# A change to a kernel

A Trainium2 kernel in Tile. Each change is traced through the code before it is run; then its result is given, and at the end why.

## The inputs

From the reference program:

~~~python
D_MODEL = 1024
BATCH = 1
SEQ = 256
DEPTH = 2
HEAD_DIM = 64
GDN_WIDTH = 3 * D_MODEL // 8
CONV_WIDTH = D_MODEL // 4
FOX_WIDTH = D_MODEL - GDN_WIDTH - CONV_WIDTH
MIX_WIDTH = GDN_WIDTH + CONV_WIDTH + FOX_WIDTH
GDN_HEADS = GDN_WIDTH // HEAD_DIM
FOX_HEADS = FOX_WIDTH // HEAD_DIM
GDN_SHORT_CONV = 4
GDN_CHUNK = 64
CONV_KERNEL = 31
FOX_BLOCK = 128
FFN_DENSE = ((8 * D_MODEL // 3 + 127) // 128) * 128
N_EXPERTS = 8
TOP_K = 2
FFN_EXPERT = 7 * D_MODEL // 2
MOE_BLOCK = 128
N_DENSE = (DEPTH + 1) // 2
N_MOE = DEPTH // 2
DEEPNORM_ALPHA = (2 * DEPTH) ** 0.25
DEEPNORM_BETA = (8 * DEPTH) ** -0.25
LN_EPS = 1e-5
NORM_EPS = 1e-6
IN_SIZES = (GDN_WIDTH, GDN_WIDTH, GDN_WIDTH, GDN_HEADS, GDN_HEADS, GDN_WIDTH,
            2 * CONV_WIDTH,
            FOX_WIDTH, FOX_WIDTH, FOX_WIDTH, FOX_HEADS)
IN_COLS = sum(IN_SIZES)
CHUNK = 64
WINDOW = 128
WIN_CHUNKS = WINDOW // CHUNK
BAND = (WIN_CHUNKS + 1) * CHUNK
ATTN_WIDTH = D_MODEL // 2
LRU_WIDTH = D_MODEL
def setup_inputs(seed=0):
    out = dict(first_inputs(seed))
    for name, value in second_inputs(seed + 1).items():
        if name != "x":
            out[name + "_2"] = value
    return out
def setup_inputs(seed=0):
    import zlib
    import numpy as np
    out = dict(_drawn_inputs(seed))
    spreads = {}
    factors = {'gdn_norm_w': 3.478,
     'cnv_dw_b': 3.565,
     'cnv_ln_g': 3.551,
     'cnv_ln_b': 7.442,
     'gate_bias_2': 3.543,
     'attn_sinks_2': 23.894,
     'lru_ba_2': 8.0,
     'lru_bx_2': 4.388,
     'mem_norm_2': 8.0,
     'conv_b_2': 2.873,
     'ffn2_norm_2': 4.315}
    for name, (base, spread) in spreads.items():
        noise = np.random.default_rng([zlib.crc32(name.encode()), seed]).standard_normal(out[name].shape)
        drawn = base * np.exp(spread * noise) if base else spread * noise
        out[name] = jnp.asarray(drawn.astype(out[name].dtype))
    for name, factor in factors.items():
        out[name] = (out[name] * factor).astype(out[name].dtype)
    return out
~~~

## The kernel

This version passes the check below. Parts that the changes do not touch are left out, as marked.

~~~python
import math
from itertools import chain
from contextlib import ExitStack
import numpy as np
import concourse.bass as bass
import concourse.tile as tile
from concourse import mybir
F32 = mybir.dt.float32
F32R = mybir.dt.float32r
BF16 = mybir.dt.bfloat16
I32 = mybir.dt.int32
AF = mybir.ActivationFunctionType
# ... lines 13 to 15 left out
T = 256
D = 1024
KD = 8
# ... lines 19 to 21 left out
NE = 8
ALPHA = 4.0 ** 0.25
CH = 2048
NEG = -1.0e30
LEVELS = (16, 32)
def _consts():
    p = np.arange(128)
    j, c = p[:, None], p[None, :]
    same = (j // 64) == (c // 64)
# ... lines 31 to 36 left out
    out["mL"] = np.where((c < j) & same, 0.0, NEG)
    out["mA"] = np.where((j <= c) & same, 0.0, NEG)
    out["mC"] = np.where(c <= j, 0.0, NEG)
# ... lines 40 to 55 left out
    d0 = np.where(k0 // 64 <= q0 // 64, np.abs(q0 - k0), 1.0e30)
    q1, k1 = p[:, None] + 128, np.arange(256)[None, :]
    ok = (k1 // 64 <= q1 // 64) & (k1 // 64 >= q1 // 64 - 2)
    d1 = np.where(ok, np.abs(q1 - k1), 1.0e30)
# ... lines 60 to 68 left out
    for k in order:
        v = np.asarray(out[k], np.float32)
        offs[k] = (o, v.shape[1])
        arrs.append(v)
# ... lines 73 to 77 left out
MASKS = ("mL", "mA", "mC") + tuple(f"M{b}" for b in LEVELS) + tuple(f"M_same{b}" for b in LEVELS + (64,))
# ... lines 79 to 89 left out
        cols[f"cdw{l}"] = g("cnv_dw_w")[l].reshape(31, 2, 128).transpose(2, 1, 0).reshape(128, 62)
        for n in ("cnv_dw_b", "cnv_ln_g", "cnv_ln_b", "ln_mix_g", "ln_mix_b", "ln_ffn_g", "ln_ffn_b"):
            cols[f"{n}{l}"] = _cols(g(n)[l])
        z6 = np.zeros(6, np.float32)
        rows[f"sbias{l}"] = np.concatenate([g("gdn_dt_bias")[l], z6, g("fox_f_bias")[l]])
        rows[f"alog{l}"] = np.concatenate([g("gdn_a_log")[l], z6, z6])
        for n in ("ffn1_norm", "mix_norm", "gate_bias", "conv_b", "lru_ba", "lru_bx", "lru_lambda",
                  "mem_norm", "ffn2_norm"):
            cols[f"{n}_2{l}"] = _cols(g(n + "_2")[l])
        cols[f"cw2{l}"] = g("conv_w_2")[l].reshape(4, 8, 128).transpose(2, 1, 0).reshape(128, 32)
        rows[f"sinks{l}"] = g("attn_sinks_2")[l]
    cols["final_norm"] = _cols(g("final_norm_2"))
    rows["sgn"] = np.concatenate([np.ones(6), -np.ones(12)]).astype(np.float32)
    return cols, rows
def _pack(d, axis):
    offs, arrs, o = {}, [], 0
    for k, v in d.items():
        n = v.shape[-1]
        offs[k] = (o, n)
        arrs.append(v)
        o += n
    return offs, np.ascontiguousarray(np.concatenate(arrs, axis))
_SHAPES = {
    'mix_scale': (2, 1024), 'gdn_conv_w': (2, 4, 1152), 'gdn_a_log': (2, 6), 'gdn_dt_bias': (2, 6),
    'gdn_norm_w': (2, 64), 'cnv_dw_w': (2, 31, 256), 'cnv_dw_b': (2, 256), 'cnv_ln_g': (2, 256),
    'cnv_ln_b': (2, 256), 'fox_f_bias': (2, 6), 'ln_mix_g': (2, 1024), 'ln_mix_b': (2, 1024),
    'ln_ffn_g': (2, 1024), 'ln_ffn_b': (2, 1024), 'ffn1_norm_2': (2, 1024), 'mix_norm_2': (2, 1024),
    'gate_bias_2': (2, 3072), 'attn_sinks_2': (2, 8), 'conv_w_2': (2, 4, 1024), 'conv_b_2': (2, 1024),
    'lru_ba_2': (2, 1024), 'lru_bx_2': (2, 1024), 'lru_lambda_2': (2, 1024), 'mem_norm_2': (2, 1024),
    'ffn2_norm_2': (2, 1024), 'final_norm_2': (1024,),
}
_z = {k: np.zeros(s, np.float32) for k, s in _SHAPES.items()}
_c, _r = _params(_z)
P_OFF, _pa = _pack(_c, 1)
R_OFF, _ra = _pack(_r, 0)
P_N, R_N = _pa.shape[1], _ra.shape[0]
SMALL = {
    'x': (128, KD, T), 'mem': (128, KD, T), 'cst': C_ARR.shape, 'pc': (128, P_N), 'pr': (1, R_N),
    'wrt': (128, KD, NE), 'lru': (2, 2, 128, 8, 64),
}
STREAM = {
    's1': 2 * D * 3218 + 2 * D * D + 3 * D * FF,
    'sm': NE * 3 * D * FE,
    's2': 2 * (D * 6400 + 512 * D + D * D + 512 * D + D * D + D * D + 6 * D * FF),
}
RAW = 4
NG2 = 12
CS = 1024
# ... lines 138 to 144 stand in the diff
FILL = dict(s='c'*4,g='c'*7)
# ... lines 146 to 155 stand in the diff
QPERM = [0, 4, 1, 5, 2, 6, 3, 7]
class K:
    def __init__(self, tc, nc, a, ctx):
# ... lines 159 to 164 stand in the diff
        self.wp = ep(name="wp", bufs=1)
        dram = ep(name="dram", bufs=1, space=bass.MemoryType.DRAM)
        self.kv = [dram.tile([128, KD, T], F32, name=f"kv{l}") for l in range(2)]
        self.kvdone, self.later = [[], []], []
        self.pm = ep(name="pm", bufs=1, space=PSUM)
        self.ph = None
        self.spare = ()
        self.more, self.nraw, self.apart, self.early = 0, 0, False, []
        self.lazy, self.nlazy, self.pin, self.free = None, 0, False, 0
    def act(self, out, in_, func, bias=0.0, scale=1.0, **kw):
        if func == AF.Copy:
            return self.nc.scalar.activation(out, in_, func, scale=scale, **kw)
        return self.nc.scalar.activation(out, in_, func, bias=bias, scale=scale, **kw)
    def tt(self, out, a, b, op):
        return self.nc.vector.tensor_tensor(out=out, in0=a, in1=b, op=op)
    def ts(self, out, a, s1, op0, s2=None, op1=None):
        if op1 is None:
            return self.nc.vector.tensor_scalar(out=out, in0=a, scalar1=s1, scalar2=None, op0=op0)
        return self.nc.vector.tensor_scalar(out=out, in0=a, scalar1=s1, scalar2=s2, op0=op0, op1=op1)
    def stt(self, out, a, s, b, op0, op1):
        return self.nc.vector.scalar_tensor_tensor(out=out, in0=a, scalar=s, in1=b, op0=op0, op1=op1)
    def mm(self, out, l, r, start, stop, **kw):
        return self.nc.tensor.matmul(out, lhsT=l, rhs=r, start=start, stop=stop, skip_group_check=True, **kw)
    def mm3(self, out, lp, rp, start, stop):
        (lh, ll), (rh, rl) = lp, rp
        self.mm(out, lh, rh, start, False)
        self.mm(out, lh, rl, False, False)
        self.mm(out, ll, rh, False, stop)
    def tr(self, out, in_):
        n = in_.shape[0]
        return self.nc.tensor.transpose(out, in_, self.c("ident")[:n, :n])
    def split(self, h, l, src, scale=None):
        if scale is None:
            return (self.act(h, src, AF.Copy),
                    self.tt(l, src, h.bitcast(F32), ALU.subtract))
        return (self.act(h, src, AF.Copy, scale=scale),
                self.stt(l, src, scale, h.bitcast(F32), ALU.mult, ALU.subtract))
    def c(self, n):
        o, w = C_OFF[n]
        return self.cst[:, o:o + w]
    def p(self, n, i=None):
        o, w = P_OFF[n]
        return self.pc[:, o:o + w] if i is None else self.pc[:, o + i:o + i + 1]
    def r(self, n):
        o, w = R_OFF[n]
        return self.pr[:, o:o + w]
    def setup(self):
# ... lines 212 to 215 left out
        self.wrt = self.base.tile([128, KD, NE], F32, name="wrt")
        self.ready, self.done, self.once = 0, False, False
    def setup2(self):
# ... lines 219 to 222 left out
        if self.ready == 1:
            ld(out=self.pc, in_=a['pc'])
            self.gch = []
            for l in range(2):
                t = self.base.tile([128, 36], F32, name=f"gch{l}")
                keep(self.ts(t, self.p(f"gcw{l}"), 0.5, ALU.mult))
                self.gch.append(t)
# ... lines 230 to 243 left out
    def setup3(self):
# ... lines 245 to 259 left out
        for l in range(2):
            t = w(f"cdwh{l}", 62)
            keep(self.ts(t, self.p(f"cdw{l}"), 0.5, ALU.mult))
            self.cdw.append(t)
            t = w(f"gnm{l}", 3)
            keep(self.ts(t, self.p(f"mix_scale{l}")[:, 0:3], self.p(f"gnw{l}"), ALU.mult))
            self.gnm.append(t)
            for n in self.hb:
                t = w(f"{n}{l}", P_OFF[f"{n}_2{l}"][1])
                keep(self.ts(t, self.p(f"{n}_2{l}"), 0.5, ALU.mult))
                self.hb[n].append(t)
        self.lam, self.lspt = lam, sp
        self.lsp = [sp[:, l * KD:l * KD + KD] for l in range(2)]
        for l in range(2):
            self.negA.append(w(f"negA{l}", 18))
    def run_pieces(self, st, pieces, pre=None, whole=False):
        i = 0
        while i < len(pieces):
            n, j = 0, i
            while j < len(pieces) and n + pieces[j][4] <= (FIRST if pre and not i else CH):
                n += pieces[j][4]
                j += 1
            if i or not pre:
                got, raw = self.early.pop(0) if self.early else (pieces[i:j], None)
                assert got == pieces[i:j]
                raw = raw or self.load_chunk(st, pieces[i:j], n)
            else:
                raw = pre
            o = 0
            while whole and i < j:
                w = pieces[i][4]
                yield pieces[i], raw[:, o:o + w]
                o += w
                i += 1
            while i < j:
                w, m = 0, i
                while m < j and w + pieces[m][4] <= CS:
                    w += pieces[m][4]
                    m += 1
                hi = self.wp.tile([128, CS], F32R, name="hi", tag="hi", bufs=NHL)
                lo = self.wp.tile([128, CS], F32R, name="lo", tag="lo", bufs=NHL)
                two = (self.act(hi[:, :w], raw[:, o:o + w], AF.Copy),
                       self.tt(lo[:, :w], raw[:, o:o + w], hi[:, :w].bitcast(F32), ALU.subtract))
                self.free -= 1
                if self.pin and self.free < 0:
                    for inst in two:
                        self.tc.keep_in_program_order(inst)
                o += w
                w = 0
                for q in pieces[i:m]:
                    yield q, (hi[:, w:w + q[4]], lo[:, w:w + q[4]])
                    w += q[4]
                i = m
    def preload(self, st, pieces, m):
        i = 0
        for _ in range(m):
            n, j = 0, i
            while j < len(pieces) and n + pieces[j][4] <= CH:
                n += pieces[j][4]
                j += 1
            self.early.append((pieces[i:j], self.load_chunk(st, pieces[i:j], n)))
            i = j
    def raw(self):
        if self.more and self.apart:
            return self.ph.tile([128, CH], F32, name="raw2", tag="raw2", bufs=self.more)
        if self.more:
            i = self.nraw
            self.nraw += 1
            if SPOS <= i < SPOS + len(self.spare):
                return self.ph.tile([128, CH], F32, name="raw3", tag=self.spare[i - SPOS], bufs=2)
            i -= len(self.spare) if i >= SPOS else 0
            if i % (RAW + self.more) < self.more:
# ... lines 332 to 340 stand in the diff
        return raw
    def bank(self, tag="mm", shape=(2, 256), dt=F32):
        return self.pm.tile([128] + list(shape), dt, name="ps_" + tag, tag=tag, bufs=PSB[tag])
    def sb(self, shape, name, dt=F32, bufs=1):
        return self.ph.tile([128] + list(shape), dt, name=name, tag=name, bufs=bufs)
    def projS(self, *args, **kw):
        for _ in self.projG(*args, **kw):
            pass
    def projG(self, st, groups, K_, rhs, evict, korder=None, hook=None, pre=None, pin=False, whole=None):
        order = korder or list(range(K_))
        pieces = self.pieces(groups, order)
        it = self.run_pieces(st, pieces, pre, whole is not None)
        i0, m = 0, 0
        self.pin, self.free = self.lazy is not None, FREE
        for g in groups:
            banks = [self.bank('mm' if j < PSB['mm'] else 'fx') for j in range((len(g) + 1) // 2)]
            for n, k in enumerate(order):
                for j in range(len(g)):
                    if pin:
                        self.pin, self.free = m % (CS // 128) == 0, 0
                    _, lp = next(it)
                    if pin:
                        self.pin = False
                    m += 1
                    if whole is not None:
                        self.mm(banks[j // 2][:, j % 2], lp, whole[:, k], (n == 0 and (j % 2 == 0)), (n == K_ - 1))
                        if m % 4 == 0 and (n, j) != (K_ - 1, len(g) - 1):
                            yield
                        continue
                    if j == 0:
                        rp = rhs(k)
                    self.mm3(banks[j // 2][:, j % 2], lp, rp, start=(n == 0 and (j % 2 == 0)), stop=(n == K_ - 1))
                    if m % (CS // 128) == 0 and (n, j) != (K_ - 1, len(g) - 1):
                        yield
            if not pin:
                self.pin, self.lazy = False, None
            self.mem_evict()
            if hook:
                hook()
            for j in range(0, len(g), 2):
                n = min(2, len(g) - j)
                evict(i0 + j, n, banks[j // 2][:, :n])
            i0 += len(g)
            yield
    def pieces(self, groups, order):
        return [(n, ix, k * 128, c0, 128) for g in groups for k in order for (n, ix, c0) in g]
    def projM(self, *args, **kw):
        for _ in self.projMG(*args, **kw):
            pass
    def projMG(self, st, name, idx, col0, w, K_, lhs, evict, tag="mm", pin=False, whole=None):
        pieces = [(name, idx, k * 128, col0, w) for k in range(K_)]
        it = self.run_pieces(st, pieces, None, whole is not None)
        banks = [self.bank(tag, shape=(512,)) for _ in range(2)]
        for k in range(K_):
            lh, ll = lhs(k) if whole is None else (None, None)
            new = k % (CS // w) == 0
            if new and k:
                yield
            if pin:
                self.pin, self.free = new, 0
            _, rp = next(it)
            if pin:
                self.pin = False
            for t in range(2):
                s = slice(t * 128, t * 128 + 128)
                if whole is not None:
# ... lines 407 to 411 left out
        yield
    def stats(self, n, mean, late_=LATE, st=None):
        st = self.bank("st", shape=(2, 2)) if st is None else st
# ... lines 415 to 418 left out
        def add(c, z):
            late, last = c >= max(1, n - late_), c == n - 1
            whole = last and not late
            if mean:
# ... lines 423 to 428 left out
                else:
                    acc = keep.get('za')
                    if acc is None:
                        acc = keep['za'] = self.base.tile([128, T], F32, name="sz", tag="sz", bufs=1)
                    self.tt(acc, keep['z'], z, ALU.add)
                    keep['z'] = acc
                    if whole:
                        mms(0, acc, True, True)
# ... lines 437 to 451 left out
    def rstd(self, var, name, o=None):
        if o is None:
# ... lines 454 to 474 left out
    def rms_finish(self, st, n=D, out=None):
# ... lines 476 to 482 left out
        R = out[0] if out else self.small([T], "R", bufs=2)
# ... lines 484 to 499 left out
        return self.tc.tile_pool(name="phase", bufs=1)
    def ffn(self, st, n1, n3, n2, idx, evict, rms=None, mid=None, mid2=None):
        box = {}
        h = self.ph.tile([128, KF, T], F32R, name="ffh", tag="ffh", bufs=1)
        l = self.ph.tile([128, KF, T], F32R, name="ffl", tag="ffl", bufs=1)
        def ev(i, n, ps):
            f = i // 2
            R = box.get('R')
            if R is not None:
# ... lines 509 to 516 left out
        def rhs(k):
            pair = self.xhl(k)
            if rms and k == KD - 1 and not box:
                box['R'] = rms()
# ... lines 521 to 538 left out
        st, add = self.stats(KD, True)
# ... lines 540 to 549 left out
        st, add = self.stats(KD, False) if gain else (None, None)
# ... lines 551 to 562 left out
    def ffn_block1(self, l):
        with self.phase() as self.ph:
            z, st, ev = self.resid_ln()
            self.ffn('s1', 'ffn_w1', 'ffn_w3', 'ffn_w2', l, ev, mid=self.mem_stats,
                     mid2=(lambda: self.mem_load('b2')) if UNITS['b2'] else None)
            b = self.ln_finish(st, D, 1e-5)
            self.ln_apply(z, b, f"ln_ffn_g{l}", f"ln_ffn_b{l}")
            self.mem_units('b2')
    def resid_rms(self, scale, gain):
        z = self.new_x("z")
        st, add = self.stats(KD, False)
# ... lines 574 to 583 left out
    def softmax_T(self, segs, sink=None, scale=1.0):
        ns = len(segs)
        m = self.small([2], "fmx", bufs=4)
        sm = self.small([2], "fsum", bufs=4)
        pp = self.ph.tile([128, 2, T], F32, name="fp", tag="fp", bufs=2)
        for j, (s, n) in enumerate(segs):
            self.nc.vector.tensor_reduce(out=m[:, j:j + 1], in_=s, axis=AX.X, op=ALU.max, negate=sink is None)
        if sink is not None:
# ... lines 592 to 596 left out
        if sink is not None:
            es = self.small([2], "fes", bufs=4)
            self.act(es[:, :ns], m[:, :ns], AF.Exp, bias=sink)
            self.tt(sm[:, :ns], sm[:, :ns], es[:, :ns], ALU.add)
# ... lines 601 to 608 left out
        sT = self.ph.tile([128, 4, 128], F32, name="fpT", tag="fpT", bufs=3)
        self.act(sT[:, :i], pt[:, :i], AF.Copy)
        out, i = [], 0
        for s, n in segs:
            out.append(sT[:, i:i + n // 128])
            i += n // 128
        return out
    def mixer1(self, l, first=False):
        with self.phase() as self.ph:
            self._mixer1(l, first)
    def _mixer1(self, l, first):
# ... lines 620 to 622 left out
        n0 = dict(q=0, k=384, v=768, gate=1164, ga=1548, gb=1804, fq=2060, fk=2444, fv=2828)
        cols = lambda n, m: [(W, l, n0[n] + i * 128) for i in range(m)]
        qkv = [self.g2("qkv") for _ in range(3)]
        fb = self.new_x("fb")
        gl, fq, fk = fb[:, 0:2], fb[:, 2:5], fb[:, 5:8]
# ... lines 628 to 630 left out
        def ev_qkv(first):
            def ev(i0, n, ps):
                for j in range(n):
# ... lines 634 to 636 left out
                    raw, acc = self.tmp("craw"), self.tmp("cacc")
                    self.act(raw, ps[:, j], AF.Copy)
                    self.act(acc, ps[:, j], AF.Copy, scale=w(0))
                    for s in (1, 2, 3):
                        self.stt(acc[:, s:], raw[:, :T - s], w(s), acc[:, s:], ALU.mult, ALU.add)
                    th = self.tmp("cth")
                    self.act(th, acc, AF.Tanh)
                    self.stt(qkv[m][:, i], th, 1.0, acc, ALU.add, ALU.mult)
                    if not first:
                        fill(FILL.get(f"e{i0 + j}", ''))
# ... lines 647 to 682 left out
        rest = cols('fq', 3) + cols('fk', 3) + cols('gate', 3)
        cl = [cols('v', 3)[:2], cols('v', 3)[2:], cols('gb', 2), cols('ga', 2)] + [rest[i:i + PG] for i in range(0, 9, PG)]
        pair = lambda k: (self.xh[:, k], self.xl[:, k])
        def parts():
            yield from self.projMG('s1', 'w_in_v', l, 0, 402, KD, pair, ev_v, "fx", whole=x if WHOLE[0] == 'w' else None)
            i0 = 0
            for i, gr in enumerate(cl):
                yield from self.projG('s1', [gr], KD, pair, lambda j, n, ps, i0=i0: evict(i0 + j, n, ps),
# ... lines 691 to 694 left out
        def fill(p):
            for n in p:
                if n == 'c':
                    next(stream, None)
                else:
                    for _ in range(int(n)):
                        next(conv, None)
# ... lines 702 to 704 left out
        fill(FILL.get('s', ''))
# ... lines 706 to 730 left out
        fill(FILL.get('l', ''))
# ... lines 732 to 745 left out
        z, st, ev = self.resid_ln()
        self.mem_load('b1')
# ... lines 748 to 750 left out
        self.mem_units('b1')
# ... lines 752 to 755 left out
    def g1(self, name):
        return self.ph.tile([128, 3, 128], F32, name=name, tag="g1", bufs=6)
    def g2(self, name, shape=(3, T)):
        return self.ph.tile([128] + list(shape), F32, name=name, tag="g2", bufs=NG2)
    def rows_r(self, src, ps_rows):
        n = src.shape[2]
        rx = self.ph.tile([128, 2, 128], F32, name="rx", tag="rx", bufs=1)
# ... lines 763 to 779 left out
    def gdn(self, l, qkv, lr, g, lnb, fill):
# ... lines 781 to 790 left out
        self.stt(rA, lr[:, :, 0:6], -math.log(8.0), gcp[:, :, 0:6], ALU.add, ALU.add)
# ... lines 792 to 796 left out
        fill(FILL.get('g', ''))
        rp = self.bank("sm", shape=(2, 128))
        self.rows_r(rv, rp)
        rows = self.ph.tile([128, T], F32R, name="rows", tag="rows", bufs=1)
# ... lines 801 to 826 left out
        fill(FILL.get('d', ''))
# ... lines 828 to 848 left out
        At = [self.g2("A", (6, 128)) for _ in range(2)]
        dl = self.ph.tile([128, 12, 16], F32, name="dl", tag="dl", bufs=1)
# ... lines 851 to 855 left out
        xt = self.ph.tile([128, 12, 16], F32, name="xt16", tag="xt16", bufs=1)
        nc.vector.tensor_copy(out=xt, in_=d16)
        prod = self.ph.tile([128, 12 * 16], F32, name="xpr", tag="xpr", bufs=1)
        for i0 in range(0, 16, 2):
            dd = self.ph.tile([128, 2, 192], F32, name="dd", tag="dd", bufs=2)
# ... lines 861 to 864 left out
            fill(FILL.get(f'i{i0 // 2}', ''))
# ... lines 866 to 872 left out
        X = [self.g2("X", (6, 128)) for _ in range(2)]
        XT = [self.g2("XT", (6, 128)) for _ in range(2)]
# ... lines 875 to 879 left out
        for b in LEVELS:
            for t in range(2):
# ... lines 882 to 898 left out
                fill(FILL.get(f'v{(b == 32) * 2 + t}', ''))
                n = self.ph.tile([128, 6, 2 * b], F32, name="xc", tag=f"xc{b}", bufs=2)
# ... lines 901 to 905 left out
        fill(FILL.get('a', ''))
# ... lines 907 to 935 left out
        fill(FILL.get('w', ''))
# ... lines 937 to 940 left out
        for c in range(1, 4):
            s = self.g1("S")
            nc.gpsimd.memset(s, 0.0)
            S.append(s)
        for c in range(4):
# ... lines 946 to 976 left out
            fill(FILL.get(f's{c}', ''))
# ... lines 978 to 1000 left out
    def conv_taps(self, l, uu):
        acc = self.cv = self.ph.tile([128, 2, T], F32, name="cvacc", tag="cv", bufs=1)
        w = lambda i, j: self.cdw[l][:, i * 31 + j:i * 31 + j + 1]
        for i in range(2):
            self.ts(acc[:, i], uu[:, i], w(i, 30), ALU.mult, self.p(f"cnv_dw_b{l}", i), ALU.add)
        yield
        for s in range(1, 31):
            for i in range(2):
                self.stt(acc[:, i, s:], uu[:, i, :T - s], w(i, 30 - s), acc[:, i, s:], ALU.mult, ALU.add)
            yield
    def conv_norm(self, l, G):
        acc = self.cv
        st, add = self.stats(2, True)
        for i in range(2):
            add(i, acc[:, i])
        b = self.ln_finish(st, 256, 1e-5)
        for i in range(2):
            t1 = self.tmp()
            self.tt(t1, acc[:, i], b[:, 0], ALU.mult)
            self.tt(t1, t1, b[:, 1], ALU.add)
            self.act(G[:, 3 + i], t1, AF.Identity, bias=self.p(f"cnv_ln_b{l}", i), scale=self.p(f"cnv_ln_g{l}", i))
    def fox(self, l, fq, fk, fv, logf, mh, ml):
# ... lines 1023 to 1030 left out
        cr = self.ph.tile([128, T], F32R, name="cr", tag="cr", bufs=1)
        self.act(cr, pr.rearrange("p t c -> p (t c)"), AF.Copy)
        for i in range(3):
            PT = []
            for par in range(2):
# ... lines 1036 to 1039 left out
                for t, a, n in ((0, 0, 128), (1, 256, 256)):
# ... lines 1041 to 1047 left out
                    segs.append((ps[:, a:a + n], n))
                PT.append(self.softmax_T(segs))
# ... lines 1050 to 1057 left out
    def moe(self, l):
        with self.phase() as self.ph:
            z, st, ev = self.resid_moe()
            self.mem_load('b3')
            self.mix_out(l, *self.mixed, ev)
            self.routed = self.route(z, *st)
            self.mem_units('b3')
            self.more, self.nraw, self.spare = MORE, 0, SPARE
# ... lines 1066 to 1068 left out
    def router_weights(self, l):
        sm = lambda sh, n: self.small(sh, n, bufs=1)
        g, b = (self.p(f"ln_mix_{n}{l}") for n in "gb")
        wb = sm([KD, NE], "rwb")
        self.rw9, s, self.rws = sm([KD, NE + 1], "rw9"), sm([2, NE], "rwp"), sm([2, NE], "rws")
        self.ag = sm([2, KD], "rag")
        bc = lambda v: v[:, :, None].to_broadcast([128, KD, NE])
        self.tt(self.rw9[:, :, :NE], self.wrt, bc(g), ALU.mult)
        self.nc.gpsimd.memset(self.rw9[:, :, NE:], 1.0)
        self.tt(wb, self.wrt, bc(b), ALU.mult)
        for i, w in enumerate((self.rw9[:, :, :NE], wb)):
# ... lines 1080 to 1085 left out
        ps = self.bank("sm", shape=(2, NE))
# ... lines 1087 to 1089 left out
    def resid_moe(self):
        z = self.new_x("z")
        x = self.x
        st = self.bank("st", shape=(2, 12))
        zt = [self.ph.tile([128, 4, 128], F32, name="zt", tag="es", bufs=2) for _ in range(2)]
# ... lines 1095 to 1121 left out
    def route(self, z, st, zt, pt):
        nc = self.nc
        m = self.small([2], "ln_mu")
        self.ts(m, st[:, :, 2 + NE], 1.0 / D, ALU.mult)
# ... lines 1126 to 1132 left out
        lg, wt = self.small([2, NE], "lg"), self.small([2, NE], "lgw")
        for t in range(2):
            self.stt(wt[:, t], self.rws[:, 0], mr[:, t:t + 1], self.rws[:, 1], ALU.mult, ALU.add)
            self.stt(lg[:, t], st[:, t, 2:2 + NE], r[:, t:t + 1], wt[:, t], ALU.mult, ALU.add)
        pair = lambda w, ax: (w[:, :, :, None] if ax else w[:, :, None, :]).to_broadcast([128, 2, NE, NE])
        gt, eq = self.tmp("rgt", (2, NE, NE)), self.tmp("req", (2, NE, NE))
        self.tt(eq, pair(lg, 0), pair(lg, 1), ALU.is_equal)
        low = self.c("low8").rearrange("p (a b) -> p a b", a=NE)[:, None].to_broadcast([128, 2, NE, NE])
# ... lines 1141 to 1143 left out
        place = self.small([2, NE], "place")
        nc.vector.tensor_reduce(out=place, in_=gt, axis=AX.X, op=ALU.add)
        sel = self.small([2, NE], "sel", BF16)
        self.ts(sel, place, 1.5, ALU.is_lt)
        rp = self.bank("fx", shape=(3, NE))
        for j, i, t in ((0, 0, 0), (1, 1, 0), (1, 0, 1), (2, 1, 0), (2, 1, 1)):
            self.mm(rp[:, j], self.trib[:, i], sel[:, t], start=(j == 0), stop=True)
        xth, xtl = self.new_hl()
        xth, xtl = [w.rearrange("p (t c) (b a) -> p t c b a", t=2, b=2) for w in (xth, xtl)]
        part = lambda w, t, h: w[:, t, 2 * h:2 * h + 2].rearrange("p c b a -> p (c b) a")
        x1 = [self.ph.tile([128, 4, 128], F32, name="x1", tag="hh", bufs=2) for _ in range(2)]
        for t in range(2):
            self.ts(x1[t], pt[t], r[:, t:t + 1], ALU.mult, mr[:, t:t + 1], ALU.add)
        for t in range(2):
            x0, hi = self.ph.tile([128, 4, 128], F32, name="x0", tag="hl", bufs=2), part(xth, t, 0)
            self.act(hi, zt[t], AF.Identity, bias=mr[:, t:t + 1], scale=r[:, t:t + 1])
            self.act(x0, zt[t], AF.Identity, bias=mr[:, t:t + 1], scale=r[:, t:t + 1])
            self.tt(part(xtl, t, 0), x0, hi.bitcast(F32), ALU.subtract)
        for t in range(2):
            hi = part(xth, t, 1)
            self.act(hi, pt[t], AF.Identity, bias=mr[:, t:t + 1], scale=r[:, t:t + 1])
            self.tt(part(xtl, t, 1), x1[t], hi.bitcast(F32), ALU.subtract)
        rank = self.small([2, NE], "rank")
        self.stt(rank, rp[:, 0:2], 1.0, sel, ALU.add, ALU.mult)
        self.ts(rank, rank, -1.0, ALU.add)
        def rest():
            mx = self.small([2], "gmx")
            nc.vector.tensor_reduce(out=mx, in_=lg, axis=AX.X, op=ALU.max)
            bc = lambda w: w[:, :, None].to_broadcast([128, 2, NE])
            gate = self.small([2, NE], "gatee")
            self.tt(gate, lg, bc(mx), ALU.subtract)
            self.act(gate, gate, AF.Exp)
            self.tt(gate, gate, sel, ALU.mult)
            gs = self.small([2], "gsum")
            nc.vector.tensor_reduce(out=gs, in_=gate, axis=AX.X, op=ALU.add)
            nc.vector.reciprocal(gs, gs)
            self.tt(gate, gate, bc(gs), ALU.mult)
            cnt = self.small([1], "cnt")
            nc.vector.tensor_reduce(out=cnt, in_=rp[:, 2], axis=AX.X, op=ALU.max)
            cnti = self.small([1], "cnti", I32)
            nc.vector.tensor_copy(out=cnti, in_=cnt)
            return gate, cnti
        def rest2():
            b = self.bank("st")
            for i, col in enumerate((r, mr)):
                for t in range(2):
                    self.mm(b[:, i, t * 128:t * 128 + 128], col[:, t:t + 1].to_broadcast([128, 128]), self.c("ident"),
                            start=(i == 0 and t == 0), stop=True)
            acc = self.new_x("acc")
            for c in range(KD):
                self.tt(acc[:, c], z[:, c], b[:, 0], ALU.mult)
                self.tt(acc[:, c], acc[:, c], b[:, 1], ALU.add)
            return acc
        def rest3(acc):
            for c in range(KD):
                self.act(acc[:, c], acc[:, c], AF.Identity, bias=self.ag[:, 1, c:c + 1], scale=self.ag[:, 0, c:c + 1])
        tok = lambda w: w.rearrange("p t c b a -> p t (c b) a")
        return tok(xth), tok(xtl), rank, rest, rest2, rest3
    def _moe(self, l):
        nc = self.nc
        xth, xtl, rank, rest, rest2, rest3 = self.routed
        box = {}
        def gates():
            box['gate'], box['cnti'] = rest()
            return box['gate']
        def sums(n):
            if n == 0:
                box['acc'] = rest2()
# ... lines 1212 to 1235 stand in the diff
        st = self.ln_apply(acc, b, f"ln_ffn_g{l}", f"ln_ffn_b{l}", gain="ffn1_norm_20")
        self.mem_units('b5')
        return st
    def up_pieces(self, e, fb, names=('moe_w1', 'moe_w3')):
        return [(n, e, k * 128, fb * 512, 512) for n in names for k in range(KD)]
    def _experts(self, l, xth, xtl, rank, gates, sums, tile_, add, es):
        nc = self.nc
        NB = FE // 512
        if tile_:
# ... lines 1245 to 1258 stand in the diff
                for t in range(2):
                    for src in (xth, xtl):
                        self.mm(ps, src[:, t, c], oh[:, t], start=(n == 0), stop=(n == 3))
                        n += 1
                x32 = self.ph.tile([128, 2, 128], F32, name="xg32", tag="xg32", bufs=2)
                g, b = self.p(f"ln_mix_g{l}", c), self.p(f"ln_mix_b{l}", c)
                if e0 or c % 2:
                    self.act(x32, ps, AF.Identity, bias=b, scale=g)
                    self.act(h[:, c], x32, AF.Copy)
                else:
# ... lines 1269 to 1275 stand in the diff
            for e in range(2):
                ps = self.bank("sm", shape=(2, 128))
                for t in range(2):
                    self.tr(ps[:, t], oh[:, t, e].bitcast(F32))
                self.act(oht[:, e], ps, AF.Copy)
            gp = self.bank("sm", shape=(2,))
            for e in range(2):
                for t in range(2):
                    self.mm(gp[:, e:e + 1], oh[:, t, e].bitcast(F32), gate[:, t, e0 + e:e0 + e + 1],
                            start=(e == 0 and t == 0), stop=(t == 1))
            gs = self.small([2], "gslot")
# ... lines 1287 to 1292 stand in the diff
            for n in ('moe_w1', 'moe_w3'):
                ps[n] = self.bank(shape=(512,))
                pieces = self.up_pieces(e, fb, (n,))
                for (_, _, r, _, _), wp in self.run_pieces('sm', pieces):
                    k = r // 128
                    self.mm3(ps[n], (h[:, k], lo[:, k]), wp, start=(k == 0), stop=(k == KD - 1))
            s = self.ph.tile([128, 4, 128], F32, name="es", tag="es", bufs=2)
            sv = s.rearrange("p a b -> p (a b)")
            self.act(sv, ps['moe_w1'], AF.Silu)
            self.tt(sv, sv, ps['moe_w3'], ALU.mult)
            return s
        def down(e, fb, s):
            pt = self.bank("sm", shape=(4, 128))
            for j in range(4):
                self.tr(pt[:, j], s[:, j])
            hh = self.ph.tile([128, 4, 128], F32R, name="hh", tag="hh", bufs=2)
            hl = self.ph.tile([128, 4, 128], F32R, name="hl", tag="hl", bufs=2)
            self.split(hh, hl, pt)
            if fb == 0:
                st['y'] = [self.pm.tile([128, 512], F32, name=f"py{i}", tag="fx", bufs=PSB["fx"]) for i in range(2)]
            end = fb == NB - 1
            last = end and e == NE - 1
            def part(i, w, j):
                self.mm3(st['y'][i], (hh[:, j], hl[:, j]), w, start=(fb == 0 and j == 0), stop=(end and j == 3))
            if last:
                for i in range(2):
                    pieces = [('moe_w2', e, fb * 512 + j * 128, i * 512, 512) for j in range(4)]
                    for (_, _, r, _, _), w in self.run_pieces('sm', pieces):
                        part(i, w, (r % 512) // 128)
                    finish(e, i)
                return
            pieces = [('moe_w2', e, fb * 512 + j * 128, 0, 1024) for j in range(4)]
            for (_, _, r, _, _), w in self.run_pieces('sm', pieces):
                for i in range(2):
                    part(i, [v[:, i * 512:i * 512 + 512] for v in w], (r % 512) // 128)
# ... lines 1328 to 1333 stand in the diff
            yh = self.ph.tile([128, 4, 128], F32R, name="yh", tag="yh", bufs=2)
            yl = self.ph.tile([128, 4, 128], F32R, name="yl", tag="yl", bufs=2)
            self.split(yh, yl, st['y'][i].rearrange("p (a b) -> p a b", a=4), gs)
            for c in range(0, 4, 2):
                ps = self.bank("sm")
                for a in range(2):
                    for n, src in enumerate((yh, yl)):
                        self.mm(ps[:, a], src[:, c + a], oht.rearrange("p t s -> p (t s)"), start=(n == 0 and a == 0),
                                stop=(n == 1))
                c0 = 4 * i + c
                self.tt(acc[:, c0:c0 + 2], acc[:, c0:c0 + 2], ps, ALU.add)
# ... lines 1345 to 1364 stand in the diff
    def ffn_block2(self, n, l, st, gain):
        with self.phase() as self.ph:
            z, st2, h, lo, ev = None, None, None, None, None
            box = {}
            def evict(c0, n_, ps):
                if not box:
                    box['r'] = self.resid_rms(0.5, gain)
                box['r'][4](c0, n_, ps)
            self.ffn('s2', f"{n}_w_gate_2", f"{n}_w_up_2", f"{n}_w_down_2", l, evict, lambda: self.rms_finish(st)[0])
            z, st2, h, lo, _ = box['r']
            self.x, self.xh, self.xl = z, h, lo
            return st2
    def mem_stats(self):
        mt = self.raw().rearrange("p (k t) -> p k t", k=KD)
        self.nc.sync.dma_start(out=mt, in_=self.a['mem'])
        st, add = self.stats(KD, False)
        for c in range(KD):
            add(c, mt[:, c])
        self.mem = self.rms_finish(st, out=(self.small([T], "memR", bufs=1), self.small([2], "memr", bufs=1)))
    def mem_pieces(self, l, u):
        W = 'w_mem_kv_2'
        h = u % 2
        if u < 2:
            return [(W, l, k * 128, (2 * h + j) * 128, 128) for k in range(KD) for j in range(2)]
        return [(W, l, k * 128, 512 + h * T, T) for k in range(KD)]
    def mem_load(self, *at):
        self.mts = {}
        for l in sorted(set(l for a in at for l, _ in UNITS[a])):
            mt = self.raw().rearrange("p (k t) -> p k t", k=KD)
            self.nc.sync.dma_start(out=mt, in_=self.a['mem'])
            for k in range(KD):
                self.act(mt[:, k], mt[:, k], AF.Copy, scale=self.p(f"mem_norm_2{l}", k))
            self.mts[l] = mt
    def mem_units(self, at):
        for l, u in UNITS[at]:
            mt = self.mts[l]
            ps = self.bank("mm" if at in ("b3", "b4") else "sm")
            h = u % 2
            n = 0
            for (_, _, r, c, w), wt in self.run_pieces('s2', self.mem_pieces(l, u), whole=True):
                k = r // 128
                if u < 2:
                    self.mm(ps[:, n % 2], wt, mt[:, k], n == 0, k == KD - 1)
                else:
                    for t in range(2):
                        self.mm(ps[:, t], mt[:, k, t * 128:t * 128 + 128], wt, n == 0 and t == 0, k == KD - 1)
                n += 1
            self.kvdone[l].append(u)
            self.later.append((l, u, ps))
        if at in ("b3", "b4"):
# ... lines 1415 to 1423 left out
    def mem_kv(self, l):
        R, r = self.mem
        done = self.kvdone[l]
        km = [self.u("w", "km") for _ in range(4)]
        vm = [[self.u("w", "vm") for _ in range(2)] for _ in range(2)]
# ... lines 1429 to 1443 left out
        mh = [self.u("m", "mmh", F32R) for _ in range(KD)]
        ml = [self.u("m", "mml", F32R) for _ in range(KD)]
# ... lines 1446 to 1465 left out
    def mixer2(self, l, st):
        with self.phase() as self.ph:
            return self._mixer2(l, st)
    def _mixer2(self, l, st):
# ... lines 1470 to 1476 left out
        gi = [self.u("m", "gi") for _ in range(KD)]
# ... lines 1478 to 1483 left out
        aa = [self.u("w", "aa") for _ in range(KD)]
# ... lines 1485 to 1502 left out
        yr = [self.u("br", "yr") for _ in range(KD)]
# ... lines 1504 to 1507 left out
        step = iter(range(KD))
        self.projS('s2', [cl[i:i + 2] for i in range(0, KD, 2)], KD, self.xhl, ev_y,
                   hook=lambda: [lru(next(step)) for _ in range(2)])
        qs = [self.u("w", "qs") for _ in range(4)]
# ... lines 1512 to 1523 left out
        oh = [self.u("br", "oh", F32R) for _ in range(4)]
        ol = [self.u("br", "ol", F32R) for _ in range(4)]
        dist = self.c("dist")
        for i in range(4):
            PT = []
            for kv in range(2):
# ... lines 1530 to 1533 left out
                ss = self.ph.tile([128, 384], F32, name="ss", tag="ss", bufs=2)
# ... lines 1535 to 1537 left out
                PT.append(self.softmax_T([(ss[:, :128], 128), (ss[:, 128:], 256)], sink=self.r(f"sinks{l}")[:, h:h + 1]))
# ... lines 1539 to 1553 left out
        lh = [self.u("br", "lh", F32R) for _ in range(KD)]
        ll = [self.u("br", "ll", F32R) for _ in range(KD)]
# ... lines 1556 to 1559 left out
        cq = [self.u("w", "cq") for _ in range(4)]
# ... lines 1561 to 1565 left out
        mh = [self.u("br", "mah", F32R) for _ in range(4)]
        ml = [self.u("br", "mal", F32R) for _ in range(4)]
# ... lines 1568 to 1587 left out
        gh = [self.u("m", "gh", F32R) for _ in range(KD)]
        gl = [self.u("m", "gl", F32R) for _ in range(KD)]
        def merge(c):
            br = (('w_attn_out_2', 4, oh, ol), ('w_mem_out_2', 4, mh, ml), ('w_lru_out_2', 8, lh, ll))
            first = None
            for b, (n, K_, h_, l_) in zip((0, 2, 1), br):
# ... lines 1594 to 1597 left out
                if first is None:
# ... lines 1599 to 1609 left out
        z, st2, h, lo, ev = self.resid_rms(1.0, f"ffn2_norm_2{l}")
        groups = [[('w_out_2', l, c * 128) for c in range(0, 4)]] + [[('w_out_2', l, c * 128)] for c in range(4, 8)]
        self.projS('s2', groups, KD, lambda k: (gh[k], gl[k]), ev)
        self.x, self.xh, self.xl = z, h, lo
# ... lines 1614 to 1624 left out
        st, add = self.stats(KD, False)
# ... lines 1626 to 1628 left out
    def final(self, st, out):
        R, _ = self.rms_finish(st)
# ... lines 1631 to 1634 left out
    def lru_load(self, l):
        nc = self.nc
        w = [self.u("m", "lruw", shape=(2, 128)) for _ in range(KD)]
# ... lines 1638 to 1654 left out
        st = self.moe(1)
# ... lines 1656 to 1676 left out
def _stream(inp, log, size):
    out = np.empty((size,), np.float32)
    cache = {}
    for pieces, off, n in log:
        dst = out[off:off + 128 * n].reshape(128, n)
        o = 0
        for name, idx, row, col, w in pieces:
# ... lines 1684 to 1688 left out
def _smalls(inp):
# ... lines 1690 to 1693 left out
    return {
        'x': tl(g('x')[0]), 'mem': tl(g('mem_2')[0]), 'cst': C_ARR, 'pc': _pack(cols, 1)[1],
        'pr': _pack(rows, 0)[1][None, :],
        'wrt': np.ascontiguousarray(g('moe_router')[0].reshape(KD, 128, NE).transpose(1, 0, 2)),
# ... lines 1698 to 1711 left out
def kernel(**inputs):
# ... lines 1713 to 1718 left out
    for n, s in STREAM.items():
        arrays["in_" + n] = _stream(inputs, k.log[n], s)
# ... lines 1721 to 1723 left out
~~~

## The check

Each version is built for the chip and then run in the instruction-level simulator with its race detector on. The run must end, and the outputs must be finite and agree with the reference within bounds. A version can fail by a data race, a semaphore race, a deadlock, NaN or inf, wrong values, a read of memory that it has not written, or a refusal by the build. The simulator fills memory that was never written with NaN and refuses most reads of bytes that still belong to an earlier tile. Tile gives a tile its slot at its first write; tiles of one tag take their slots in the order in which the code first writes them, while other ready work may be reordered; a deadlock over slots is found when the kernel is built.

## Change 1, to the kernel above

~~~diff
--- before.py
+++ after.py
@@ -138,7 +138,7 @@
 FIRST = 768
 NHL = 4
 LATE = 1
-MORE = 2
+MORE = 0
 AHEAD = 2
 FREE = 1
 PRE = 4
@@ -146,10 +146,13 @@
 WHOLE = 'wwwwwpppwww'
 PG = 2
 SPOS = 6
-SUMS = 2
+SUMS = 0
+SUMS2 = 3
+PREP = 2
+PSTEP = 1
 SPLIT = 4
-SPARE = ('xgh', 'xgl')
-UNITS = {'b1': (), 'b2': (), 'b3': ((0, 0),), 'b4': ((0, 2),), 'b5': ((0, 3),)}
+SPARE = ()
+UNITS = {'b1': (), 'b2': (), 'b3': ((0, 0), (0, 1)), 'b4': ((0, 2),), 'b5': ((0, 3),)}
 SETUP = (2, 5)
 NU = {'br': 32, 'm': 16, 'w': 18}
 PSB = {'mm': 3, 'sm': 2, 'fx': 2, 'st': 1}
@@ -159,6 +162,7 @@
         self.tc, self.nc, self.a, self.ctx = tc, nc, a, ctx
         self.log = {s: [] for s in STREAM}
         self.pos = {s: 0 for s in STREAM}
+        self.where = {}
         self.cur = None
         ep = lambda **kw: ctx.enter_context(tc.tile_pool(**kw))
         self.base = ep(name="base", bufs=1)
@@ -332,9 +336,12 @@
                 return self.ph.tile([128, CH], F32, name="raw2", tag="raw2", bufs=self.more)
         return self.wp.tile([128, CH], F32, name="raw", tag="raw", bufs=RAW)
     def load_chunk(self, st, pieces, n):
-        off = self.pos[st]
-        self.pos[st] += 128 * n
-        self.log[st].append((tuple(pieces), off, n))
+        key = tuple(pieces)
+        off = self.where.get(key)
+        if off is None:
+            off = self.where[key] = self.pos[st]
+            self.pos[st] += 128 * n
+            self.log[st].append((key, off, n))
         raw = self.raw()
         src = self.a[st][off:off + 128 * n].rearrange("(p n) -> p n", p=128)
         self.nc.sync.dma_start(out=raw[:, :n], in_=src)
@@ -1212,24 +1219,20 @@
             else:
                 rest3(box['acc'])
             return box['acc']
+        self.xg, self.st = {}, {}
         self._experts(l, xth, xtl, rank, gates, sums, 0, None, range(SPLIT))
-        gate, acc, cnti = box['gate'], box['acc'], box['cnti']
+        acc, cnti = box['acc'], box['cnti']
         more, self.more = self.more, 0
         self.preload('sm', self.up_pieces(SPLIT, 0), PRE)
         self.more = more
         rv = nc.values_load(cnti[0:1, 0:1], min_val=0, max_val=T,
                             skip_runtime_bounds_check_because="a count of at most 256 tokens")
         early, self.early, self.apart = self.early, [], True
-        pos, log = self.pos['sm'], self.log['sm']
-        self.pos['sm'], self.log['sm'] = 0, []
         with self.tc.If(rv > 128):
-            for es in (range(SPLIT), range(SPLIT, NE)):
-                self._experts(l, xth, xtl, rank, lambda: gate, lambda n: acc, 1, None, es)
-        again, self.pos['sm'], self.log['sm'] = self.log['sm'], pos, log
+            self._experts(l, xth, xtl, rank, None, None, 1, None, range(NE))
         self.early, self.apart = early, False
         st, add = self.stats(KD, True, 0)
-        self._experts(l, xth, xtl, rank, lambda: gate, lambda n: acc, 0, add, range(SPLIT, NE))
-        assert self.log['sm'] == again
+        self._experts(l, xth, xtl, rank, None, None, 0, add, range(SPLIT, NE))
         self.mem_load('b4', 'b5')
         self.mem_units('b4')
         b = self.ln_finish(st, D, 1e-5)
@@ -1245,14 +1248,16 @@
             rk = self.small([2, NE], "rank2")
             self.ts(rk, rank, -128.0 * tile_, ALU.add)
             rank = rk
-        xg, st = {}, {}
+        xg, st = ({}, {}) if tile_ else (self.xg, self.st)
+        if tile_:
+            st['gate'], st['acc'] = self.st['gate'], self.st['acc']
         def prep(e0):
             oh = self.ph.tile([128, 2, 2, 128], F32R, name="oh", tag="oh", bufs=2)
             for t in range(2):
                 for e in range(2):
                     self.ts(oh[:, t, e], self.c("iota"), rank[:, t, e0 + e:e0 + e + 1], ALU.is_equal)
-            h = self.ph.tile([128, KD, 2, 128], F32R, name="xgh", tag="xgh", bufs=2)
-            lo = self.ph.tile([128, KD, 2, 128], F32R, name="xgl", tag="xgl", bufs=2)
+            h = self.ph.tile([128, KD, 2, 128], F32R, name="xgh", tag="xgh", bufs=3)
+            lo = self.ph.tile([128, KD, 2, 128], F32R, name="xgl", tag="xgl", bufs=3)
             for c in range(KD):
                 ps = self.bank("sm", shape=(2, 128))
                 n = 0
@@ -1269,7 +1274,9 @@
                     self.ts(x32, ps, g, ALU.mult, b, ALU.add)
                     self.act(h[:, c], ps, AF.Identity, bias=b, scale=g)
                 self.tt(lo[:, c], x32, h[:, c].bitcast(F32), ALU.subtract)
-            if e0 == es[0]:
+                if c % 2:
+                    yield
+            if e0 == 0 and not tile_:
                 st['gate'] = gates()
             gate = st['gate']
             oht = self.ph.tile([128, 2, 2, 128], F32R, name="oht", tag="oht", bufs=2)
@@ -1287,6 +1294,7 @@
             self.act(gs, gp, AF.Copy)
             for e in range(2):
                 xg[e0 + e] = (h[:, :, e], lo[:, :, e], oht[:, e], gs[:, e:e + 1])
+            yield
         def up(e, fb):
             h, lo = xg[e][:2]
             ps = {}
@@ -1328,6 +1336,7 @@
             if end:
                 for i in range(2):
                     finish(e, i)
+                del xg[e], st['y']
         def finish(e, i):
             acc = st['acc']
             oht, gs = xg[e][2:]
@@ -1345,20 +1354,32 @@
                 if e == NE - 1 and add:
                     for a in range(2):
                         add(c0 + a, acc[:, c0 + a])
-        prep(es[0])
-        pend = None
+        if es[0] not in xg and not tile_:
+            for _ in prep(es[0]):
+                pass
+        pend, steps = None, iter(())
         for e in es:
+            if tile_ and e % 2 == 0:
+                if pend:
+                    down(*pend)
+                    pend = None
+                for _ in prep(e):
+                    pass
             for fb in range(NB):
                 s = up(e, fb)
-                if e == es[0] and fb == SUMS:
+                if e == 0 and not tile_ and fb == SUMS:
                     st['acc'] = sums(0)
-                if e == es[0] and fb == SUMS + 1:
+                if e == 0 and not tile_ and fb == SUMS2:
                     sums(1)
                 if pend is not None:
                     down(*pend)
                 pend = (e, fb, s)
-                if e % 2 == 1 and fb == 2 and e + 1 in es:
-                    prep(e + 1)
+                if e % 2 == 1 and fb == PREP and e + 1 < NE and not tile_:
+                    steps = prep(e + 1)
+                for _ in range(PSTEP):
+                    next(steps, None)
+            for _ in steps:
+                pass
         down(*pend)
     def u(self, tag, name, dt=F32, shape=(T,)):
         return self.ph.tile([128] + list(shape), dt, name=name, tag=tag, bufs=NU[tag])
~~~

### Trace

1. The hunks in order.
- `MORE` 2 to 0: decides which tag `raw()` returns (`raw2`, the spare tags, or `raw` in pool `wp`).
- Constants: `SUMS` 0, new `SUMS2` 3, `PREP` 2, `PSTEP` 1; `SPARE` empty; `UNITS['b3']` gains `(0, 1)`, one more `mm` bank and weight chunk.
- `self.where = {}` in `__init__`.
- `load_chunk`: DRAM offsets are reused per key of pieces.
- `_moe`: `self.xg`, `self.st` shared by both outer calls; the `If` runs one call over `range(NE)`; position and log swapping removed.
- `_experts` head: `xg`, `st` chosen by `tile_`; `xgh`, `xgl` bufs 2 to 3.
- `prep` becomes a generator; `gates()` runs only for `e0 == 0` outside the `If`.
- Final `yield` in `prep`.
- `del xg[e], st['y']` at the end of `down`.
- Main loop: new `prep` schedule; `prep(4)` now runs before the `If`.

2. Python names. Does any read miss its key? `prep(0)` runs fully first and sets `st['gate']`. `sums(0)` at e=0, fb=0 sets `st['acc']`; `sums(1)` at fb=3 uses `box['acc']`. Inside the `If`, `st['gate'], st['acc']` are copied from `self.st`, and `gates`, `sums` are guarded by `not tile_`, so the `None` arguments are never called. In the third call es[0]=4 is in `xg` and `e == 0` never holds. `down(e, 6)` deletes `st['y']`; the next `down` has fb=0 and recreates it. `xg[e]` is deleted after both `finish` calls. For e=7 the `last` branch returns before the `del`. All keys are present when read.

3. Generator steps. The definition of `FE` is left out; the reference gives 7·1024/2 = 3584, so NB = 7. At e=1, fb=2 `steps = prep(2)`. The `next` calls at fb=2,3,4,5 stop at the yields after c=1,3,5,7; the one at fb=6 writes `oht`, `gs` and `xg[2]`, `xg[3]`. `up(2, 0)` follows that. At e=3 the same schedule yields `xg[4]`, `xg[5]`; at e=5, `xg[6]`, `xg[7]`; at e=7 `e + 1 < NE` is false. Every pair is complete before its first `up`.

4. Stream offsets. Do reused keys point to filled data? Experts 0 to 3 are logged by the first call. `preload` logs four chunks of expert 4. The `If` body finds those keys and logs the rest of experts 4 to 7; the third call finds them all, since chunking of the same pieces is the same (the old `assert self.log['sm'] == again` stated that). `_stream` fills each logged `(pieces, off, n)`. Each key is logged once, so the total stays at `NE * 3 * D * FE`. The preload grouping matches `up`: 8 pieces of 512 per name, 4 per chunk of 2048, so `assert got == pieces[i:j]` holds.

5. SBUF. `xgh` is 8·2·128·4 = 8192 bytes per partition; one more slot each of `xgh` and `xgl` adds 16384. `raw2` was 2·2048·4 = 16384 and is no longer allocated with `self.more` = 0. The printed net change is zero.

6. Tiles of pair (4,5) held across the `If`. `xgh`, `xgl`: one of three slots held, two left. `oht`: bufs=2. Pair (2,3) is last read in `finish(3, 1)` from the closing `down(*pend)` of the first call, so one slot is free at the `If`. Inside, `if pend: down(*pend)` precedes `prep(e)` for e=2,4,6, so the previous `oht` has had its last reader before the next is written; one slot suffices. `oh` is consumed within `prep`. The default bufs of `self.small` for `gslot` is left out. The printed tags close.

7. `UNITS['b3']`. Two `mm` banks of `PSB['mm']` = 3, with one `raw` slot for `mt` and the chunks in the others. `mem_pieces` with u=1 gives h=1, columns 256 and 384, 16 pieces of 128 = one chunk. The eviction under `if at in ("b3", "b4")` is left out. Nothing printed exceeds a count.

8. Tag `raw` before the `If`. `more, self.more = self.more, 0` then `self.preload('sm', self.up_pieces(SPLIT, 0), PRE)` with `PRE = 4`. Trip 0: `moe_w1` k=0..3; trip 1: `moe_w1` k=4..7; trip 2: `moe_w3` k=0..3; trip 3: `moe_w3` k=4..7. Each goes through `self.wp.tile([128, CH], F32, name="raw", tag="raw", bufs=RAW)` with `RAW = 4`, and `dma_start(out=raw[:, :n], ...)` is its first write. So four tiles take all four slots. `early, self.early, self.apart = self.early, [], True` sets them aside; `self.early, self.apart = early, False` restores them after the `If`. Their only readers are the `hi`/`lo` splits in `up(4, 0)` of the third call.

9. Tag `raw` inside the `If`. `up(0, 0)` calls `run_pieces`; `self.early` is empty, so `load_chunk` calls `raw()`. In the passing code `if self.more and self.apart:` was true with `self.more` = 2 and returned a `raw2` tile, a separate tag; that line kept the body off the four held slots. Now `self.more, self.nraw, self.spare = MORE, 0, SPARE` sets 0, and `self.more = more` restores 0. Both `if self.more and self.apart:` and `if self.more:` are false. The call falls to tag `raw`, a fifth live tile on four slots. The diff changes neither `RAW` nor `PRE`.

10. Can a held slot be released first? Tiles of one tag are first written in code order, so the four preloads take their slots before the body's first chunk. A release needs `self.act(hi[:, :w], raw[:, o:o + w], AF.Copy)` and the `lo` subtraction in the third call. Those are first writes of `hi` and `lo` tiles, which by the same rule come after the `hi` and `lo` tiles written inside the `If`. Those in turn read the body's first `raw` chunk, which waits for a slot. The cycle: body chunk needs a slot, the slot needs the third call's split, that split follows the body's split, the body's split needs the body chunk. The `If` body is traced and scheduled at build time whatever `rv` would be at run time, so the data do not avoid it.

11. Remaining places. `acc` is updated for tile 1 of all eight experts in the body and for tile 0 outside; each pair of expert and tile is added once, and `add` is passed only in the last call, at e=7. Moving `sums(0)` to fb=0 uses the `st` bank after `route` has read its statistics. No new operand kind appears on any engine.

12. Weighing. Steps 2 to 7 and 11 close on printed lines, apart from the unseen `gslot` depth and eviction lines. Steps 8 to 10 give a slot cycle on tag `raw` that holds on every schedule: four preloaded tiles live across the `If`, and the body, having lost `raw2`, asks for a fifth. It is met at build, before any simulation, so no run-time fault can precede it. The forecast is a deadlock over slots found when the kernel is built.

Verdict before the run: it deadlocks (chance of passing: 4 in 100).

### Result

The version deadlocked.

~~~text
DeadlockException: Deadlock detected!
Tile xgh_10650 (needed by I-10642, BassTileConditionalBlock from kernel.py::1231) is waiting for a slot of tag 'xgh' (without tag= or offset=, a tile's tag is its name) of pool 'phase' (bufs=3); only 1 of that tag's slots is held (by xgh_9868), but this control-flow block can't start until as many are free as its body uses.
If the tiles on a line above must be live at the same time, raise bufs= for their tag or give some of them another tag.
  line 1738, in kernel: k = _build(nc, _tile.TileContext, lambda k, out: k.run(out))
  line 1728, in _build: with tc_cls(nc) as tc:
~~~

## Trying a fix

The message names `xgh`, not the `raw` of steps 8 to 10. Pair (4,5), prepared at e=3, holds one of three slots across the `If`. The body prepares four pairs on that tag and does not use pair (4,5); this block starts only when as many of its slots are free as its body uses, so two free ones fail, contrary to step 6. The move of `prep(4)` before the `If` set it off. `oht` (`bufs=2`) has the same slip, and likely `gslot`, whose depth is unseen. Four preloads against `RAW = 4` block `raw` too, since `MORE = 0` removed `raw2`. At these `bufs`, the body's four pairs need tags with nothing held. Two one-slot tags per kind, alternating by pair, leave `b` free for it; the two saved 8192-byte slots pay for `MORE = 2`. A fourth slot would leave one held and cost space.

~~~diff
--- before.py
+++ after.py
@@ -139,5 +139,5 @@
 NHL = 4
 LATE = 1
-MORE = 0
+MORE = 2
 AHEAD = 2
 FREE = 1
@@ -1257,6 +1257,7 @@
                 for e in range(2):
                     self.ts(oh[:, t, e], self.c("iota"), rank[:, t, e0 + e:e0 + e + 1], ALU.is_equal)
-            h = self.ph.tile([128, KD, 2, 128], F32R, name="xgh", tag="xgh", bufs=3)
-            lo = self.ph.tile([128, KD, 2, 128], F32R, name="xgl", tag="xgl", bufs=3)
+            side = "b" if tile_ or e0 % 4 else "a"
+            h = self.ph.tile([128, KD, 2, 128], F32R, name="xgh", tag="xgh" + side, bufs=1)
+            lo = self.ph.tile([128, KD, 2, 128], F32R, name="xgl", tag="xgl" + side, bufs=1)
             for c in range(KD):
                 ps = self.bank("sm", shape=(2, 128))
@@ -1280,5 +1281,5 @@
                 st['gate'] = gates()
             gate = st['gate']
-            oht = self.ph.tile([128, 2, 2, 128], F32R, name="oht", tag="oht", bufs=2)
+            oht = self.ph.tile([128, 2, 2, 128], F32R, name="oht", tag="oht" + side, bufs=1)
             for e in range(2):
                 ps = self.bank("sm", shape=(2, 128))
@@ -1291,5 +1292,5 @@
                     self.mm(gp[:, e:e + 1], oh[:, t, e].bitcast(F32), gate[:, t, e0 + e:e0 + e + 1],
                             start=(e == 0 and t == 0), stop=(t == 1))
-            gs = self.small([2], "gslot")
+            gs = self.small([2], "gslot" + side, bufs=1)
             self.act(gs, gp, AF.Copy)
             for e in range(2):
~~~

Pair (4,5) sits on the `a` tags, while the body reuses the `b` tags, whose pair (2,3) ended with the first call's closing `down`. Body chunks take `raw2`, so the four preloads may stay. `xgh`, `xgl` and `raw2` again total 49152 bytes per partition, as in the passing kernel. Pair (0,1) is last read before pair (4,5) is first written on each `a` tag. The remaining risk is an unseen tag held across the block, or the pool behind `small`. Chance of passing: 82 in 100.

The patched version passed the check.

The run confirms that the four hunks together admit the block; it was not run on a chip, and no hunk was run alone, so the `raw`, `oht` and `gslot` slips are not shown separately. The patch cures the fault for the check. It keeps `prep(4)` before the `If` and gives up `MORE = 0` and the third `xgh` and `xgl` slots. The `gslot` hunk guesses at a left-out default, as the try says. No other printed place needs mending.

## Why change 1 failed

The rule that decides comes from the message: where, as here, the tag's held tile is not one that the body uses, a control-flow block starts only when as many slots of the tag are free as its body uses. Tiles whose readers are tied behind the block, as here by the tag order of step 10, cannot be released first, and the refusal with two of three slots free shows that the body counts for all three. Raising `bufs` from 2 to 3 therefore did not help.

Before the change, `e + 1 in es` was false at e=3, so no pair was prepared ahead of the `If`, and `raw2` kept the body's chunks off the four preloaded slots. By the same rule the `raw` tag would likely block too; no run showed that alone.

On a chip. The build stops while the instructions are being ordered, so no program exists and nothing reaches a chip.

The trace in hindsight. The forecast had the right outcome, a deadlock over slots at build, but the message names `xgh`, not `raw`. Step 6 saw the held tile, then closed falsely: "The printed tags close". By the message's rule "one slot suffices" for `oht` (bufs=2, one held, four body tiles) is likely false too, and `xgl` counts as `xgh` does; the message names neither. Step 12 repeats the error: "Steps 2 to 7 and 11 close". Steps 8 to 10 count correctly (four preloads, `RAW = 4`); that likely second fault is not reported, and the patched version removes it together with the first, so no run isolates it. Steps 6 (`gslot`) and 7 (eviction) rested on left-out lines; the patched version passes with `gslot` retagged and the eviction as it was.

To carry over. When a change moves a tile's first write ahead of a `tc.If` and leaves its readers after it, count per tag the slots held across the block and the slots the body uses, at most `bufs`: the patched body puts four pairs through one `b` slot that is free at its start. For a tag whose held tiles the body does not use, as `xgh` here, the block starts only when as many slots are free as its body uses, so rotation through the leftover slots cannot be assumed.
